# A change to a kernel

A Trainium2 kernel in Tile. Each change is traced through the code before it is run; then its result is given, and at the end why.

## The inputs

From the reference program:

~~~python
D_MODEL = 1024
BATCH = 1
SEQ = 128
DEPTH = 1
DEC_BATCH = 1
DEC_SEQ = 1024
PAST_LEN = 128
GRID_W = 64
MLA_HEADS = 8
Q_RANK = 384
KV_RANK = 256
NOPE_DIM = 64
ROPE_DIM = 32
MLA_V_DIM = 64
ROPE_BASE = 10000.0
Q_BLOCK = 128
MLA_SCALE = (NOPE_DIM + ROPE_DIM) ** -0.5
MLSTM_HEADS = 4
MLSTM_DK = 128
MLSTM_DV = 256
MLSTM_CHUNK = 64
FFN_HIDDEN = ((8 * D_MODEL // 3 + 255) // 256) * 256
EPS = 1e-6
IN_SIZES = (Q_RANK, KV_RANK, ROPE_DIM,
            MLSTM_HEADS * MLSTM_DK, MLSTM_HEADS * MLSTM_DK, MLSTM_HEADS * MLSTM_DV,
            4 * MLSTM_HEADS, MLSTM_HEADS * MLSTM_DV, 2 * D_MODEL)
N_IN = Q_RANK + KV_RANK + ROPE_DIM + 2 * MLSTM_HEADS * MLSTM_DK + 2 * MLSTM_HEADS * MLSTM_DV + 4 * MLSTM_HEADS + 2 * D_MODEL
kernel_name = "hybrid_mla_mlstm_diffusion_step"
~~~

The reference program's inputs, by name, type and shape:

~~~text
x_prompt: float32 [1, 128, 1024]
x_sample: float32 [1, 1024, 1024]
cache_ckv: float32 [1, 1, 128, 256]
cache_krope: float32 [1, 1, 128, 32]
state_C: float32 [1, 1, 2, 4, 256, 128]
state_n: float32 [1, 1, 2, 4, 128]
state_m: float32 [1, 1, 2, 4]
c: float32 [1, 1024]
c_ctx: float32 [1024]
w_mod: float32 [1, 1024, 6144]
b_mod: float32 [1, 6144]
g_norm_mix: float32 [1, 1024]
w_in: float32 [1, 1024, 5808]
b_gates: float32 [1, 16]
g_q_norm: float32 [1, 384]
w_uq: float32 [1, 384, 768]
g_kv_norm: float32 [1, 256]
w_ukv: float32 [1, 256, 1024]
g_mlstm_norm: float32 [1, 1024]
w_o_mla: float32 [1, 512, 1024]
w_o_mlstm: float32 [1, 1024, 1024]
w_out: float32 [1, 1024, 1024]
g_norm_ffn: float32 [1, 1024]
w_ffn_in: float32 [1, 1024, 5632]
w_ffn_out: float32 [1, 2816, 1024]
g_final: float32 [1024]
~~~

## The kernel

This version passes the check below. Parts that the changes do not touch are left out, as marked.

~~~python
import contextlib
import itertools
import numpy as np
import concourse.bass as bass
import concourse.tile as tile
from concourse import mybir
from concourse.masks import make_identity
F32 = mybir.dt.float32
R32 = mybir.dt.float32r
I32 = mybir.dt.int32
AF = mybir.ActivationFunctionType
ALU = mybir.AluOpType
# ... lines 13 to 15 left out
P = 128
D = 1024
# ... lines 18 to 20 left out
T = TP + TS
NCH = T // P
# ... lines 23 to 35 left out
FFN = 2816
NF = FFN // P
HK = NF // 2
# ... lines 39 to 43 left out
GT = T // 2
# ... lines 45 to 48 left out
class K:
# ... lines 50 to 53 left out
    def nm(self, s):
        self.n += 1
        return f"{s}_{self.n}"
# ... lines 57 to 68 left out
    def load_w(self, src, kt, w, bufs=None):
# ... lines 70 to 78 left out
    def mm3(self, out, lhs, rhs, first, last):
# ... lines 80 to 82 left out
        self.pe = mm(out, lhs[1], rhs[0], start=False, stop=last).ins
# ... lines 84 to 91 left out
    def rsqrt(self, ssq, width, n, pool):
# ... lines 93 to 98 left out
        for _ in range(3):
# ... lines 100 to 103 left out
    def row_rstd(self, rbc, acc, n, pool, pp, tag, chunks=CHUNKS):
        nc = self.nc
        for c0, cw in chunks:
# ... lines 107 to 109 left out
            for i in range(nt):
                nc.tensor.matmul(st[:, i:i + 1], acc[:, c0 + at[i]:c0 + at[i] + P], self.ones[:, 0:1],
# ... lines 112 to 121 left out
    def sq_acc(self, acc, x, first, pool, w=T, tag="sq", bufs=None):
        nc = self.nc
        if first:
            nc.scalar.activation(acc, x, AF.Square)
        else:
            s = pool.tile([P, w], F32, name=self.nm("sq"), tag=tag, bufs=bufs)
            nc.scalar.activation(s, x, AF.Square)
            nc.vector.tensor_add(acc, acc, s)
# ... lines 130 to 158 left out
    def dram(self):
# ... lines 160 to 178 left out
        self.d_g = t([NF, P, T], F32, name="d_g")
    V_GMIX, V_GFFN, V_GFIN, V_GML, V_GQ, V_GKV, V_BG = 0, 8, 16, 24, 32, 35, 37
    def wstream(self, specs, ahead=2, prime=False):
# ... lines 182 to 191 left out
        for i, (_, kt, w) in enumerate(specs):
# ... lines 193 to 195 left out
            self.last = self.hi(h, raws[i]), self.lo(l, raws[i], h)
# ... lines 197 to 199 left out
    def tick(self, n=1):
        while n and self.q:
# ... lines 202 to 208 left out
    def flush(self, keep=0):
        while len(self.stores) > keep:
            self.nc.sync.dma_start(*self.stores.pop(0))
    def drain(self):
        self.tick(10 ** 6)
    def rows(self, rbc, acc, n, pool, pp, tag):
        nc = self.nc
        W = acc.shape[-1]
# ... lines 217 to 219 left out
        for i in range(nt):
            nc.tensor.matmul(st[:, i:i + 1], acc[:, at[i]:at[i] + P], self.ones[:, 0:1], start=True, stop=True)
# ... lines 222 to 239 left out
    def inputs(self):
# ... lines 241 to 251 left out
        pp = self.pp = ps.enter_context(self.tc.tile_pool(name="ps1", bufs=1, space=PSUM, reuse_waits="tile"))
# ... lines 253 to 256 left out
        self.sp = mm.enter_context(self.pool("u"))
# ... lines 258 to 277 left out
    def start(self, vp):
        nc, a, pp = self.nc, self.a, self.pp
        es = contextlib.ExitStack()
        sp = es.enter_context(self.pool("s1"))
# ... lines 282 to 297 left out
        def gemv(b):
# ... lines 299 to 301 left out
            rows = sp.tile([2, 512], F32, name=self.nm("rows"), tag="rows", bufs=2)
# ... lines 303 to 317 left out
        def row(f):
# ... lines 319 to 321 left out
            for e in range(2):
                if e == 0 or f in (2, 3):
                    t = sp.tile([P, D], F32, name=self.nm("mj"), tag="mj")
# ... lines 325 to 335 left out
        acc, rbc = ar[:, 0], ar[:, 1]
# ... lines 337 to 340 left out
        def loadv(h, j):
# ... lines 342 to 348 left out
            self.last = self.hi(w[0], r), self.lo(w[1], r, w[0])
            wv[h, j] = [t.rearrange("p (k f) -> p k f", k=4) for t in w]
        def stats(j):
            c = slice(j * GT, (j + 1) * GT)
            for k in range(KD):
                self.sq_acc(acc[:, c], xv(k, j), k == 0, sp, GT, "sq", 2)
            for _ in self.rows(rbc[:, c], acc[:, c], D, sp, pp, "mm"):
                pass
# ... lines 357 to 453 left out
        for h in range(HM):
            for grp in (GA, GB):
                for k in range(KD):
# ... lines 457 to 462 left out
                    if h and grp is GA:
                        with self.tc.issue_after(self.last[0]), self.tc.issue_after(self.last[1]):
                            self.tick()
                    elif grp is GB:
                        with self.tc.issue_after(self.last[0]), self.tc.issue_after(self.last[1]):
# ... lines 468 to 470 left out
        for _ in pre:
            pass
# ... lines 473 to 502 left out
    def z_lat(self, x):
# ... lines 504 to 506 left out
        def lat_pair(names, ws, sq, acc):
            def dst(g):
# ... lines 509 to 511 left out
                return [R[nm][:, col(j, g)] for nm, _ in names for j in range(2)]
            def done(g):
                for nm, _ in names:
                    if nm == "sp":
                        nc.sync.dma_start(self.d_sp.rearrange("p (j t) -> p j t", j=2)[:, :, g * HT:(g + 1) * HT],
                                          R[nm].rearrange("p (j t) -> p j t", j=2)[:, :, g * HT:(g + 1) * HT])
                for i, nm in enumerate(sq):
                    for j in range(2):
                        self.sq_acc(acc[:, col(j, g)], R[nm][:, col(j, g)], i == 0, self.sp, HT, "u2", self.ub)
            self.pair(ws, x, (0, 1), dst, done, tick=2)
        acc = self.M(2, [P, T], "lacc")
        lat_pair((("zkv0", 0), ("zkv1", 1)), (a["w_zkv"][0], a["w_zkv"][1]), ("zkv0", "zkv1"), acc)
        self.push(self.norm([R["zkv0"], R["zkv1"]], acc, self.V_GKV, 0))
        lat_pair((("sp", 3), ("zq2", 4)), (a["w_sp"], a["w_zq"][2]), (), None)
        self.drain()
        acc = self.M(2, [P, T], "lacc")
        lat_pair((("zq0", 0), ("zq1", 1)), (a["w_zq"][0], a["w_zq"][1]), ("zq2", "zq0", "zq1"), acc)
        self.push(self.norm([R["zq0"], R["zq1"], R["zq2"]], acc, self.V_GQ, 2))
    def norm(self, zs, acc, off, row):
        nc = self.nc
        yield from self.rows(acc, acc, len(zs) * P, self.sp, self.pp, "mx")
        yield
        for f, z in enumerate(zs):
            nc.vector.scalar_tensor_tensor(z, z, self.vec[:, off + f:off + f + 1], acc, op0=ALU.mult, op1=ALU.mult)
# ... lines 536 to 539 left out
    def z_qk(self, h, x):
        nc, a, pp = self.nc, self.a, self.pp
        t = []
        def dst(g):
# ... lines 544 to 546 left out
        self.pair([a["w_q"][h], a["w_k"][h]], x, (0, 1), dst, lambda g: None, tick=2)
# ... lines 548 to 566 left out
    def z_big(self, p, x):
        nc = self.nc
        z = {}
        def dst(g):
            z[g] = self.M((0, 1)[g] if p % 2 else (3, 5)[g], [P, 2, 2, HT], "zo")
            return [z[g][:, i, j] for i in range(2) for j in range(2)]
        def done(g):
# ... lines 574 to 580 left out
        self.pair([self.a["w_big"][2 * p + i] for i in range(2)], x, (0, 1), dst, done, tick=1)
    def background(self):
# ... lines 583 to 590 left out
        def acc():
# ... lines 592 to 596 left out
        for i in range(32):
# ... lines 598 to 605 left out
            for n in range(2):
                acc()
# ... lines 608 to 616 left out
        acc()
# ... lines 618 to 636 left out
    def gates(self):
        nc, a, o, pp = self.nc, self.a, self.o, self.pp
        V, S = nc.vector, nc.scalar
        M = self.M(4, [P, T], "g")
# ... lines 641 to 645 left out
        I, F, A, U, L, Z, N, E = (g() for _ in range(8))
# ... lines 647 to 672 left out
        for r, st, _ in dirs:
# ... lines 674 to 676 left out
        for r, st, _ in dirs:
            V.tensor_tensor_scan(F[r][:, ::st], Z[r], I[r][:, ::st], NEG, op0=ALU.add, op1=ALU.max)
        nc.gpsimd.memset(GB, 0.0)
        for r, _, e in dirs:
# ... lines 681 to 711 left out
        for r, _, e in dirs:
# ... lines 713 to 753 left out
    def proj(self):
# ... lines 755 to 761 left out
        cc, cch, ccl = (self.sp.tile([P, 2, P], dt, name=n, tag="u2", bufs=self.ub)
# ... lines 763 to 768 left out
        for p in range(4):
# ... lines 770 to 781 left out
            t = self.sp.tile([P, TP], F32, name=self.nm("kc"), tag="u2", bufs=self.ub)
# ... lines 783 to 802 left out
        for b in range(2):
            zq = []
            for f in range(3):
                t = self.M(2 + f, [P, 2, GT], "zq", R32)
                zq.append((t[:, 0], t[:, 1]))
                for j in range(2):
                    zr = self.sp.tile([P, HT], F32, name=self.nm("zr"), tag="u2", bufs=self.ub)
# ... lines 810 to 827 left out
            def rope(p):
                nonlocal w
                t = self.stage()
                for i, (c0, cw) in enumerate(self.HC[:2]):
                    r = [self.sp.tile([P, HT], F32, name=self.nm("rp"), tag="u2", bufs=self.ub) for _ in range(2)]
# ... lines 833 to 845 left out
    def fill(self, n=1):
        with self.tc.issue_after(self.pe):
            for _ in range(n):
# ... lines 849 to 851 left out
    def z2(self, mm):
# ... lines 853 to 858 left out
        with self.pool("ml", side="right") as mp, self.tc.tile_pool(name="ps2", bufs=1, space=PSUM, reuse_waits="tile") as pp:
# ... lines 860 to 870 left out
            for i in range(-3, n + 1):
# ... lines 872 to 901 left out
                for w in side:
                    for _ in w if w is not head or i == n else ():
                        pass
# ... lines 905 to 927 left out
    def mfront(self, d, c, carried, second, S, E, Q, W):
# ... lines 929 to 932 left out
        last = c == (NCH - 1 if d == 0 else 1)
        K = None if last else h4(S[:, 1])
        def work():
# ... lines 936 to 941 left out
            if not last:
# ... lines 943 to 1057 left out
    def attention(self):
        tc, nc, a = self.tc, self.nc, self.a
        self.e3 = contextlib.ExitStack()
        pp = self.e3.enter_context(tc.tile_pool(name="ps3", bufs=1, space=PSUM, reuse_waits="tile"))
        with tc.tile_pool(name="at", bufs=1, reuse_waits="tile") as ap:
# ... lines 1063 to 1085 left out
            for _ in self.maxima(*units[0]):
                pass
# ... lines 1088 to 1090 left out
            for i, (h, b) in enumerate(units):
# ... lines 1092 to 1096 left out
                U = self.unit(h, b)
                if (h, b) == (HA - 1, 1):
                    self.early()
                for c in range(U["nc"]):
                    self.scores(U, c)
                    late.append((U, c))
                    for _ in range(2 if U["nc"] > 1 else 9):
                        next(nxt, None)
                    while len(late) > self.LAG:
# ... lines 1106 to 1119 left out
                    if n > N0:
                        p += NOM / (NS - N0)
                        while p >= 1:
# ... lines 1123 to 1125 left out
                for _ in nxt:
                    pass
# ... lines 1128 to 1130 left out
            tail = itertools.chain(self.om, self.first())
            while self.post:
                self.post = [g for g in self.post if next(g, 0)]
                next(tail, None)
            for _ in tail:
                pass
# ... lines 1137 to 1197 left out
    def maxima(self, h, b):
        nc, pp = self.nc, self.pp
        q, k, _ = self.sets[h % 2]
# ... lines 1201 to 1226 left out
    def scores(self, U, c):
        nc, ap = self.nc, self.ap
        q, k, _ = self.sets[U["h"] % 2]
# ... lines 1230 to 1257 left out
    def values(self, U, c):
# ... lines 1259 to 1261 left out
        if c == 0:
            while len(self.post) > 1:
                for _ in self.post.pop(0):
                    pass
# ... lines 1266 to 1304 left out
    def take(self, shape, name, dt=R32, pool=None):
        i = next(i for i, s in enumerate(self.slots) if pool is None or s[0].name == pool)
        s = self.slots.pop(i)
        t = s[0].tile(list(shape), dt, name=self.nm(name), tag=s[1])
        self.slot_of[id(t)] = s, t
        return t, s
    def free(self, s):
        self.slots.append(s)
    def merge(self):
# ... lines 1314 to 1319 left out
        y = [[[self.take([P, 4, HT], "y", F32) for _ in range(2)] for _ in range(2)] for _ in range(2)]
        self.out = {}
        self.builds = self.both(*(self.y_ops(g, y[g]) for g in (1, 0)))
        with pool("ma") as ap:
# ... lines 1324 to 1334 left out
            for f in range(KD):
# ... lines 1336 to 1339 left out
                for c in (2, 3, 0, 1):
# ... lines 1341 to 1344 left out
                    if f > 3 and (0, "T1") not in self.out:
                        next(self.builds)
            while (0, "T1") not in self.out:
                next(self.builds)
        self.e3.close()
        pp = self.pp = es.enter_context(tc.tile_pool(name="ps4", bufs=1, space=PSUM, reuse_waits="tile"))
# ... lines 1351 to 1353 left out
        self.sp = es.enter_context(pool("st"))
        self.slots += [(self.yt, f"t{i}") for i in range(6)]
        for k in range(KD):
            nc.vector.tensor_scalar(self.A2[:, k, :], self.mod2[:, 2, k, :], 1.0,
                                    self.vec[:, self.V_GFFN + k:self.V_GFFN + k + 1], op0=ALU.add, op1=ALU.mult)
        self.w_out()
    def both(self, *gens):
        gens = list(gens)
        while gens:
            for g in list(gens):
                if next(g, gens) is gens:
                    gens.remove(g)
                yield
    def room(self, n):
        while len(self.slots) < n:
            yield
    def operand(self, key, t, s=None):
        yield from self.room(2)
        (h, s0), (l, s1) = self.take([P, 4, HT], "xh"), self.take([P, 4, HT], "xl")
        self.hi(h, t)
        yield
        self.lo(l, t, h)
        self.out[key] = (h, l, (s0, s1))
        if s:
            self.free(s)
        yield
    def y_ops(self, g, B):
        sub = lambda o, x, y: self.nc.gpsimd.tensor_tensor(o, x, y, op=ALU.subtract)
        ((b11, s11), (b12, s12)), ((b21, s21), (b22, s22)) = B
        yield from self.operand((g, "B11"), b11)
        yield from self.room(1)
        t1, st1 = self.take([P, 4, HT], "t1", F32)
        sub(t1, b12, b11)
        self.free(s11)
        yield
        yield from self.operand((g, "T1"), t1)
        sub(t1, b22, t1)
        sub(b12, b22, b12)
        yield
        yield from self.operand((g, "T2"), t1)
        yield from self.operand((g, "T3"), b12, s12)
        sub(t1, b21, t1)
        yield from self.operand((g, "B22"), b22, s22)
        yield from self.operand((g, "B21"), b21, s21)
        yield from self.operand((g, "T4"), t1, st1)
    def operand_of(self, g, nm):
        n = 0
        while (g, nm) not in self.out:
            next(self.builds)
            n += 1
            assert n < 100, (g, nm, len(self.slots))
        return self.out[g, nm]
    def wo_w(self):
        nc, a = self.nc, self.a
        steps = [(w, p) for w, _ in self.WO for p in range(0, KD // 2, 2)]
        raws = []
        def load(i):
            w, p = steps[i]
            if w[0] == "A":
                f, c = p + 4 * (int(w[1]) - 1), 512 * (int(w[2]) - 1)
                src = a["w_o"][f:f + 2, :, c:c + 512]
            else:
                src = self.d_wo[p:p + 2, int(w[1]) - 1]
            t = self.wp.tile([P, 2, 512], F32, name=self.nm("wr"), tag="wr", bufs=self.wb[0])
            nc.sync.dma_start(t, src.rearrange("q p c -> p q c"))
            raws.append(t)
        load(0)
        load(1)
        for i in range(len(steps)):
            if i + 2 < len(steps):
                load(i + 2)
            r = raws.pop(0)
            for q in range(2):
                t = self.wp.tile([P, 2, 4, P], R32, name=self.nm("wo"), tag="wo", bufs=self.wb[1])
                x = r[:, q].rearrange("p (k f) -> p k f", k=4)
                self.hi(t[:, 0], x)
                self.lo(t[:, 1], x, t[:, 0])
                yield t
    WO = (("A11", "B11"), ("S1", "T1"), ("S2", "T2"), ("S3", "T3"), ("S4", "B22"), ("A12", "B21"), ("A22", "T4"))
    def w_out(self):
# ... lines 1434 to 1440 stand in the diff
        X = {}
        def xload(i):
            e, j = {3: (1, 1), 4: (0, 1), 5: (0, 0), 6: (1, 0)}[i]
            for g in range(2):
                X[i, g] = self.take([P, 4, HT], "xt", F32)
                c = g * GT + j * HT
                nc.sync.dma_start(X[i, g][0], a["xT"][4 * e:4 * e + 4, :, c:c + HT].rearrange("f p t -> p f t"))
        def step(i, g, p, b):
            D = blk[g]
            d = [D[q][0][:, p] if q in D else None for q in range(4)]
            if i < 2:
                nc.scalar.copy(d[i], b)
            elif i == 2:
                add(d[2], d[0], b)
                G.tensor_tensor(d[1], d[1], d[2], op=ALU.add)
            else:
                q = {3: 3, 4: 1, 5: 0, 6: 2}[i]
                add(d[q], d[1] if i == 3 else d[q], b)
                if i == 3:
                    add(d[2], d[2], b)
                e, j = q // 2, q % 2
                f, c = p + 4 * e, g * GT + j * HT
                self.residual(d[q], d[q], X[i, g][0][:, p], self.mod2[:, 0, f], c, HT)
                r = acc[g][:, j * HT:(j + 1) * HT]
                if i in (3, 5) and p == 0:
                    nc.scalar.activation(r, d[q], AF.Square)
                else:
                    s = sp.tile([P, HT], F32, name=self.nm("sq"), tag="u2", bufs=self.ub)
                    nc.scalar.activation(s, d[q], AF.Square)
                    G.tensor_tensor(r, r, s, op=ALU.add)
                nc.sync.dma_start(self.d_x1[f, :, c:c + HT], d[q])
        def half(g, j):
            self.row_rstd(acc[g][:, j * HT:(j + 1) * HT], acc[g][:, j * HT:(j + 1) * HT], D, sp, pp, "m6", chunks=[(0, HT)])
            self.ready2.add((g, j))
        for i, (_, nm) in enumerate(self.WO):
            ops = [self.operand_of(g, nm) for g in range(2)]
            if i < 4:
                for g in range(2):
                    blk[g][i] = self.take([P, 4, HT], "x1", F32)
            if 2 <= i < 6:
                xload(i + 1)
            w = {}
            for g, p in [(g, p) for p in range(4) for g in range(2)] if i < 6 else [(g, p) for g in range(2) for p in range(4)]:
                if p not in w:
                    w[p] = next(ws)
                b = self.bank(pp, "mm")[:, :HT]
                h, l, _ = ops[g]
                for k in range(4):
                    self.mm3(b, (w[p][:, 0, k], w[p][:, 1, k]), (h[:, k], l[:, k]), k == 0, k == 3)
                step(i, g, p, b)
                next(self.builds, None)
                if i == 6 and p == 3:
                    half(g, 0)
            for g in range(2):
                for s in ops[g][2]:
                    self.free(s)
                if i > 2:
                    self.free(X.pop((i, g))[1])
# ... lines 1499 to 1505 stand in the diff
        def modulate(e, j):
            while (g, j) not in self.ready2:
                yield
            x, t0 = D[2 * e + j][0], g * GT + j * HT
            r = acc[:, j * HT:(j + 1) * HT].unsqueeze(1).broadcast_to([P, 4, HT])
            nc.vector.tensor_mul(x, x, r)
            yield
            for p in range(4):
                k = 4 * e + p
                for lo, hi, s in ((t0, min(t0 + HT, TP), 0), (max(t0, TP), t0 + HT, 1)):
                    if lo < hi:
                        c = slice(lo - t0, hi - t0)
                        nc.scalar.activation(x[:, p, c], x[:, p, c], AF.Identity, bias=self.mod2[:, 1, k, s:s + 1],
                                             scale=self.A2[:, k, s:s + 1])
                if p % 2:
                    yield
        ((b12, s12), (b11, s11)), ((b22, s22), (b21, s21)) = (D[0], D[1]), (D[2], D[3])
        yield from modulate(0, 1)
        yield from self.operand((g, "h11"), b11)
        yield from modulate(1, 1)
        yield from self.operand((g, "h21"), b21)
        yield from modulate(0, 0)
        yield from self.room(1)
        t1, st1 = self.take([P, 4, HT], "t1", F32)
        sub(t1, b12, b11)
        self.free(s11)
        yield
        yield from self.operand((g, "t1"), t1)
        yield from modulate(1, 0)
        sub(t1, b22, t1)
        sub(b12, b22, b12)
        yield from self.operand((g, "t2"), t1)
        yield from self.operand((g, "t3"), b12, s12)
        sub(t1, b21, t1)
        self.free(s21)
        yield from self.operand((g, "h22"), b22, s22)
        yield from self.operand((g, "t4"), t1, st1)
    def residual(self, out, p, x, g, c0, cw):
        nc = self.nc
        for lo, hi, j in ((c0, min(c0 + cw, TP), 0), (max(c0, TP), c0 + cw, 1)):
            if lo < hi:
                c = slice(lo - c0, hi - c0)
                nc.vector.scalar_tensor_tensor(out[:, c], p[:, c], g[:, j:j + 1], x[:, c],
                                               op0=ALU.mult, op1=ALU.add)
    ORDER = (("A11", "B11"), ("S2", "T2"), ("S1", "T1"), ("S3", "T3"), ("A12", "B21"), ("S4", "B22"), ("A22", "T4"))
    EARLY = (("A11", "B11"), ("A12", "B21"), ("S1", "T1"), ("S2", "T2"), ("S3", "T3"), ("S4", "B22"), ("A22", "T4"))
    def w_ops(self, ra, ru, order):
        nc, wp = self.nc, self.wp
        G = nc.gpsimd
        a11, a12, a21, a22 = ra[:, 0:4], ra[:, 4:8], ru[:, 0:4], ru[:, 4:8]
        s = lambda: wp.tile([P, 4, P], F32, name=self.nm("ws"), tag="ws", bufs=3)
        def split(src):
            t = wp.tile([P, 2, 4, P], R32, name=self.nm("wo"), tag="wo", bufs=self.wb[1])
            self.ea = self.hi(t[:, 0], src)
            self.lo(t[:, 1], src, t[:, 0])
            return t
        s1, s2 = s(), s()
        G.tensor_tensor(s1, a21, a22, op=ALU.add)
        G.tensor_tensor(s2, s1, a11, op=ALU.subtract)
        src = {"A11": a11, "A12": a12, "A22": a22, "S1": s1, "S2": s2}
        for w, _ in order:
            if w in ("S3", "S4"):
                src[w] = s()
                G.tensor_tensor(src[w], *((a11, a21) if w == "S3" else (a12, s2)), op=ALU.subtract)
            yield split(src[w])
    def pair(self, src, x, groups, dst, done, free=None, tick=0, order=ORDER):
        nc, sp = self.nc, self.sp
        r = []
        for a in src:
            t = self.wp.tile([P, KD, P], F32, name=self.nm("wr"), tag="wr", bufs=self.wb[0])
            self.ld = nc.sync.dma_start(t, a.rearrange("p (k f) -> p k f", k=KD)).ins
            r.append(t)
        m1, u2, d = {}, {}, {}
        def add(*args):
            self.ev = nc.vector.tensor_add(*args).ins
        for i, w in enumerate(self.w_ops(*r, order)):
            nm = order[i][1]
            for g in groups:
                h, l = x(nm, g)
                b = self.bank(self.pp, "mm")[:, :HT]
                for k in range(4):
                    self.mm3(b, (w[:, 0, k], w[:, 1, k]), (h[:, k], l[:, k]), k == 0, k == 3)
                if nm == "B11":
                    m1[g] = sp.tile([P, HT], F32, name=self.nm("m1"), tag="u2", bufs=self.ub)
                    nc.scalar.copy(m1[g], b)
                    continue
                if g not in d and nm != "T2":
                    d[g] = dst(g)
                if nm == "T2":
                    u2[g] = sp.tile([P, HT], F32, name=self.nm("u2"), tag="u2", bufs=self.ub)
                    add(u2[g], m1[g], b)
                    if order is self.EARLY:
                        nc.gpsimd.tensor_tensor(d[g][1], d[g][1], u2[g], op=ALU.add)
                elif nm == "T1":
                    if order is self.EARLY:
                        nc.scalar.copy(d[g][1], b)
                    else:
                        add(d[g][1], u2[g], b)
                elif nm == "T3":
                    add(d[g][2], u2[g], b)
                    add(d[g][3], d[g][1], b)
                elif nm == "B21":
                    add(d[g][0], m1[g], b)
                elif nm == "B22":
                    add(d[g][1], d[g][1], b)
                else:
                    add(d[g][2], d[g][2], b)
                    done(g)
            if free:
# ... lines 1615 to 1621 stand in the diff
        def dst(g):
            t[g] = [sp.tile([P, GT], F32, name=self.nm(n), tag=n, bufs=m) for n, m in (("sa", 2), ("uu", 3))]
            return [y[:, j * HT:(j + 1) * HT] for y in t[g] for j in (1, 0)]
        def done(g):
            sa, uu = t[g]
            nc.scalar.activation(sa, sa, AF.Silu)
# ... lines 1628 to 1644 stand in the diff
        slots = []
        if tiles is None:
            tiles, slots = zip(*(self.take([P, 1024], "pr", F32) for _ in range(2)))
        tr, ts = (t.rearrange("p (a c) -> p a c", a=4) for t in tiles)
        for p in range(KD // 2):
            for c0 in range(0, n * P, 256):
                m = min(256, n * P - c0)
                with self.tc.issue_after(self.ld) if slots else contextlib.nullcontext():
                    for f in range(2):
                        nc.sync.dma_start(tr[:, 2 * f:2 * f + 2, :m], src(p, f).rearrange("p (h c) -> p h c", h=2)[:, :, c0:c0 + m])
                yield
                a11, a12, a21, a22 = (tr[:, i, :m] for i in range(4))
                s1, s2, s3, s4 = (ts[:, i, :m] for i in range(4))
                G.tensor_tensor(s1, a21, a22, op=ALU.add)
                G.tensor_tensor(s2, s1, a11, op=ALU.subtract)
                yield
                G.tensor_tensor(s3, a11, a21, op=ALU.subtract)
                G.tensor_tensor(s4, a12, s2, op=ALU.subtract)
                nc.sync.dma_start(dst[p][:, :, c0:c0 + m].rearrange("s p c -> p s c"), ts[:, :, :m])
                yield
        for s in slots:
            self.free(s)
    KS = ((0, 4), (4, 4), (8, 3))
    def out_ops(self, g):
        nc = self.nc
        G = nc.gpsimd
        B = {}
        def room(n):
# ... lines 1673 to 1678 stand in the diff
                t, s = self.take([P, n, HT], "gr", F32)
                c = g * GT + j * HT
                nc.sync.dma_start(t, self.d_g[i * HK + k0:i * HK + k0 + n, :, c:c + HT].rearrange("k p t -> p k t"))
                B[i, j].append((t, s))
        def split(name, x, last=False):
            o = []
            for (t, s), (k0, n) in zip(x, self.KS):
                yield from room(2)
                (h, s0), (l, s1) = self.take([P, n, HT], "xh"), self.take([P, n, HT], "xl")
                self.hi(h, t)
                self.lo(l, t, h)
                o.append((h, l, s0, s1))
                if last:
                    self.free(s)
                yield
            self.out[g, name] = o
        def sub(o, x, y, free=None):
            for (a, _), (b, _), (c, _) in zip(o, x, y):
                G.tensor_tensor(a, b, c, op=ALU.subtract)
                if free:
                    self.free(free.pop(0)[1])
                yield
        yield from load(0, 0)
        yield
        yield from split("B11", B[0, 0])
        yield from load(0, 1)
        yield from room(3)
        t1 = [self.take([P, n, HT], "t1", F32) for k0, n in self.KS]
        yield from sub(t1, B[0, 1], B[0, 0], list(B[0, 0]))
        yield from split("T1", t1)
        yield from load(1, 1)
        yield from sub(t1, B[1, 1], t1)
        yield from load(1, 0)
        yield from split("T2", t1)
        yield from sub(B[0, 1], B[1, 1], B[0, 1])
        yield from split("T3", B[0, 1], True)
        yield from sub(t1, B[1, 0], t1)
        yield from split("B21", B[1, 0], True)
        yield from split("B22", B[1, 1], True)
        yield from split("T4", t1, True)
    OUT = (("A11", "B11"), ("S1", "T1"), ("S2", "T2"), ("S3", "T3"), ("A12", "B21"), ("S4", "B22"), ("A22", "T4"))
    def out_w(self):
        nc, a = self.nc, self.a
        steps = [(w, p) for _ in range(2) for w, _ in self.OUT for p in range(KD // 2)]
        raws = []
        def load(i):
            w, p = steps[i]
            if w[0] == "A":
                src = a["w_fo"][2 * p + int(w[1]) - 1][:, (int(w[2]) - 1) * HK * P:int(w[2]) * HK * P]
            else:
                src = self.d_w[p, int(w[1]) - 1]
            r = []
            for k0, n in ((0, 8), (8, 3)):
                t = self.wp.tile([P, n * P], F32, name=self.nm("wr"), tag="wr", bufs=self.wb[0])
                nc.sync.dma_start(t, src[:, k0 * P:(k0 + n) * P])
                r.append(t)
            raws.append(r)
        load(0)
        for i in range(len(steps)):
            if i + 1 < len(steps):
                load(i + 1)
            o = []
            r = raws.pop(0)
            for e, (k0, n) in enumerate(self.KS):
                x = (r[0][:, :512], r[0][:, 512:], r[1])[e]
                t = self.wp.tile([P, 2, n * P], R32, name=self.nm("wo"), tag="wo", bufs=self.wb[1])
                self.hi(t[:, 0], x)
                self.lo(t[:, 1], x, t[:, 0])
                o += [(t[:, 0, k * P:(k + 1) * P], t[:, 1, k * P:(k + 1) * P]) for k in range(n)]
            yield o
    def ffn_out(self):
        nc, sp, pp = self.nc, self.sp, self.pp
        add = nc.vector.tensor_add
        ws = self.out_w()
        for g in range(2):
            acc = sp.tile([P, GT], F32, name=self.nm("acc"), tag="uu", bufs=3)
            D = {}
            def final(j):
                rbc = sp.tile([P, HT], F32, name=self.nm("rbc"), tag="uu", bufs=3)
                self.row_rstd(rbc, acc[:, j * HT:(j + 1) * HT], KD * P, sp, pp, "m6", chunks=[(0, HT)])
                for p in range(KD // 2):
                    for e in range(2):
                        x = D[p][0][:, 2 * e + j]
                        f = self.V_GFIN + 2 * p + e
                        nc.vector.scalar_tensor_tensor(x, x, self.vec[:, f:f + 1], rbc, op0=ALU.mult, op1=ALU.mult)
                    c = g * GT + j * HT
                    (nc.sync if g else nc.scalar).dma_start(self.o["yT"][2 * p:2 * p + 2, :, c:c + HT].rearrange("f p t -> p f t"), D[p][0][:, j::2])
            def done(p, e, j):
                f, c = 2 * p + e, g * GT + j * HT
                x1 = sp.tile([P, HT], F32, name=self.nm("x1"), tag="sa", bufs=2)
                nc.sync.dma_start(x1, self.d_x1[f, :, c:c + HT])
                x = D[p][0][:, 2 * e + j]
                self.residual(x, x, x1, self.mod2[:, 3, f], c, HT)
                self.sq_acc(acc[:, j * HT:(j + 1) * HT], x, p == 0 and e == j, sp, HT, "u2", self.ub)
            for i, (_, nm) in enumerate(self.OUT):
                n = 0
                while (g, nm) not in self.out:
                    next(self.builds)
                    n += 1
                    assert n < 100, (g, nm, len(self.slots))
                X = self.out.pop((g, nm))
                if i == 0:
                    D = {p: self.take([P, 4, HT], "d", F32) for p in range(KD // 2)}
                self.reserve = KD // 2 if g == 0 and i > 4 else 0
                for p in range(KD // 2):
                    w = next(ws)
                    b = self.bank(pp, "mm")[:, :HT]
                    k = 0
                    for (h, l, _, _), (k0, n) in zip(X, self.KS):
                        for q in range(n):
                            self.mm3(b, w[k], (h[:, q], l[:, q]), k == 0, k == HK - 1)
                            k += 1
                    d = [D[p][0][:, q] for q in range(4)]
                    if i < 2:
                        nc.scalar.copy(d[i], b)
                    elif i == 2:
                        add(d[2], d[0], b)
                        add(d[1], d[1], d[2])
                    elif i == 3:
                        add(d[2], d[2], b)
                        add(d[3], d[1], b)
                        done(p, 1, 1)
                    elif i == 4:
                        add(d[0], d[0], b)
                        done(p, 0, 0)
                    elif i == 5:
                        add(d[1], d[1], b)
                        done(p, 0, 1)
                    else:
                        add(d[2], d[2], b)
                        done(p, 1, 0)
                    for _ in range(2):
                        if not (g == 0 and i < 5 and (1, "B11") in self.out):
                            next(self.builds, None)
                for h, l, s0, s1 in X:
                    self.free(s0)
                    self.free(s1)
                if i == 5:
                    final(1)
# ... lines 1818 to 1829 stand in the diff
                self.out = {}
# ... lines 1831 to 1837 stand in the diff
def build(tc, a, o):
    K(tc, a, o).build()
def _blocks(w, cols):
    k = w.shape[0] // P
    return [np.ascontiguousarray(w[:, c].reshape(k, P, -1).transpose(1, 0, 2)).reshape(P, -1) for c in cols]
def layout(inp):
    g = {k: np.asarray(v) for k, v in inp.items()}
    f = np.float32
    d = {}
    x = np.concatenate([g["x_prompt"][0], g["x_sample"][0]], 0)
    d["xT"] = x.T.reshape(KD, P, T)
    d["cT"] = np.stack([g["c_ctx"], g["c"][0]], 1).reshape(KD, P, 2).transpose(1, 0, 2)
    wm = g["w_mod"][0]
    d["wm1"] = np.stack([np.concatenate([wm[:, c:c + 256], wm[:, D + c:D + c + 256]], 1).reshape(2, 4, P, 512)
                         .transpose(0, 2, 1, 3).reshape(2, P, 2048) for c in range(0, 768, 256)])
    d["wm3"] = np.stack([wm[:, c:c + P].T for k in range(6, KD) for c in (k * P, D + k * P)])
    d["wm2"] = wm[:, 2048:].T.reshape(32, P, D)
    d["cR"] = np.stack([g["c_ctx"], g["c"][0]])
    d["b_mod"] = g["b_mod"][0].reshape(48, P).T
    vec = np.zeros((P, 64), f)
    for off, v in ((0, g["g_norm_mix"][0]), (8, g["g_norm_ffn"][0]), (16, g["g_final"]), (24, g["g_mlstm_norm"][0]),
                   (32, g["g_q_norm"][0]), (35, g["g_kv_norm"][0])):
        vec[:, off:off + v.size // P] = v.reshape(-1, P).T
    bg = g["b_gates"][0]
    sel, selT = np.zeros((NR, 17), f), np.zeros((8, NR), f)
    for e in range(2):
        for h in range(HM):
            for c in range(NCH):
                r = 64 * e + 9 * h + c
                vec[r, 37], vec[r, 38] = bg[4 * e + h], bg[8 + 4 * e + h]
                sel[r, c if e == 0 or c == 0 else 9 - c] = 1.0
                sel[r, 9 + 4 * e + h] = selT[4 * e + h, r] = 1.0
    d["sel"], d["selT"] = sel, selT
    d["vec"] = vec
    w = g["w_in"][0]
    o = np.cumsum([0, QR, KVR, ROPE, HM * DK, HM * DK, HM * DV, 4 * HM, HM * DV, 2 * D])
    zq, zkv, kpe, mq, mk, mv, gt, mo, br = [w[:, o[i]:o[i + 1]] for i in range(9)]
    swap = np.arange(ROPE) ^ 8
    sp = np.zeros((D, P), f)
    sp[:, 0:8] = gt[:, 0:8]
    sp[:, 32:40] = gt[:, 8:16]
    sp[:, 64:96] = kpe
    sp[:, 96:128] = kpe[:, swap]
    tiles = lambda m, n=P: np.stack(_blocks(m, [slice(i, i + n) for i in range(0, m.shape[1], n)]))
    d["w_sp"] = tiles(sp)[0]
    d["w_q"], d["w_k"], d["w_v"] = tiles(mq), tiles(mk), tiles(mv, DV)
    d["w_zq"], d["w_zkv"] = tiles(zq), tiles(zkv)
    d["w_big"] = tiles(np.concatenate([mo, br], 1))
    uq = g["w_uq"][0].reshape(QR, HA, QK)
    d["w_uqn"] = tiles(uq[:, :, :NOPE].reshape(QR, HA * NOPE))
    d["w_uqr"] = tiles(np.concatenate([uq[:, :, NOPE:].reshape(QR, 2, P), uq[:, :, NOPE + swap].reshape(QR, 2, P)], 2)
                       .reshape(QR, 512), 256)
    ukv = g["w_ukv"][0].reshape(KVR, HA, NOPE + AV)
    d["w_uk"] = tiles(ukv[:, :, :NOPE].reshape(KVR, HA * NOPE))
    d["w_uv"] = tiles(ukv[:, :, NOPE:].reshape(KVR, HA * AV), 256)
    d["c_ckv"] = g["cache_ckv"][0, 0].T.reshape(2, P, TP).transpose(1, 0, 2)
    d["row"] = np.stack([np.ones(NK, f), np.zeros(NK, f)])[None]
    d["c_kr"] = g["cache_krope"][0, 0].T
    sc = np.zeros((P, 8, VW), f)
    sc[:, :, :DV] = g["state_C"][0, 0].reshape(8, DV, DK).transpose(2, 0, 1)
    sc[:, :, DV] = g["state_n"][0, 0].reshape(8, DK).T
    d["st_C"] = sc
    d["st_m"] = g["state_m"][0, 0].reshape(8, 1)
    d["w_oa"], d["w_om"], d["w_o"] = tiles(g["w_o_mla"][0]), tiles(g["w_o_mlstm"][0]), tiles(g["w_out"][0])
    wf = tiles(g["w_ffn_in"][0])
    d["w_ff"] = wf.reshape(2, NF, P, -1).transpose(1, 0, 2, 3).reshape(2 * NF, P, -1)
    d["w_fo"] = tiles(g["w_ffn_out"][0])
    i = np.arange(P)
    neg = np.zeros((P, 2, P), f)
    neg[:, 0][i[:, None] > i[None, :]] = NEG
    neg[:, 1][i[:, None] < i[None, :]] = NEG
    d["neg"] = neg
    half = ROPE // 2
    inv = np.power(f(10000.0), -np.arange(0, half, 2, dtype=f) / f(half)).astype(f)
    t = np.arange(TS)
    ang = np.stack([(t // 64).astype(f)[:, None] * inv, (t % 64).astype(f)[:, None] * inv], 1)
    cs, sn = np.cos(ang), np.sin(ang)
    rope = np.zeros((2, ROPE, T), f)
    rope[0, :, :TP] = 1.0
    rope[0, :, TP:] = np.concatenate([cs, cs], 2).reshape(TS, ROPE).T
# ... lines 1918 to 1939 left out
~~~

## The check

Each version is built for the chip and then run in the instruction-level simulator with its race detector on. The run must end, and the outputs must be finite and agree with the reference within bounds. A version can fail by a data race, a semaphore race, a deadlock, NaN or inf, wrong values, a read of memory that it has not written, or a refusal by the build. The simulator fills memory that was never written with NaN and refuses most reads of bytes that still belong to an earlier tile. Tile gives a tile its slot at its first write; tiles of one tag take their slots in the order in which the code first writes them, while other ready work may be reordered; a deadlock over slots is found when the kernel is built. The race detector takes semaphore waits and drains, with what follows from them, as order. Queue order serves between TensorE's matmuls and transposes, except in the row-tile case below; on another engine it does not order a compute instruction's write after an earlier compute instruction's read, whatever the distance. It also counts as data races, when nothing orders them, two engines on one PSUM bank and 32-partition quadrant, reads included; two matmuls from different row tiles of one tiling mode into one bank and quadrant; and two Pool instructions in which different Q7 cores both read or both write the same 16 partitions, the cores being counted from each operand's start partition. A wait on an engine's compute instruction covers its earlier compute instructions. Most reads of SBUF or PSUM bytes last written under another tensor's name are refused, padding included.

## Change 1, to the kernel above

~~~diff
--- before.py
+++ after.py
@@ -1434,7 +1434,8 @@
         nc, a, sp, pp = self.nc, self.a, self.sp, self.pp
         add, G = nc.vector.tensor_add, nc.gpsimd
         ws = self.wo_w()
-        acc = [sp.tile([P, GT], F32, name=self.nm("acc"), tag="uu", bufs=3) for _ in range(2)]
+        t, self.acc = self.take([P, 2, GT], "acc", F32)
+        acc = [t[:, g] for g in range(2)]
         blk = [{} for _ in range(2)]
         self.h2 = [{}, {}]
         self.ready2 = set()
@@ -1499,7 +1500,7 @@
             if i == 4:
                 for g in range(2):
                     half(g, 1)
-                self.builds = itertools.chain(self.builds, self.both(*(self.h2_ops(g, blk[g], acc[g]) for g in range(2))))
+                self.builds = itertools.chain(self.builds, *(self.h2_ops(g, blk[g], acc[g]) for g in range(2)))
     def h2_ops(self, g, D, acc):
         nc = self.nc
         sub = lambda o, x, y: nc.gpsimd.tensor_tensor(o, x, y, op=ALU.subtract)
@@ -1615,7 +1616,7 @@
                 free(nm)
             self.tick(tick)
     H2 = {"B11": "h11", "B21": "h21", "B22": "h22", "T1": "t1", "T2": "t2", "T3": "t3", "T4": "t4"}
-    def ffn_in(self, p):
+    def ffn_in(self, p, groups):
         nc, sp = self.nc, self.sp
         t = {}
         last = p == NF - 1
@@ -1628,17 +1629,16 @@
             nc.gpsimd.tensor_tensor(uu, uu, sa, op=ALU.mult)
             nc.sync.dma_start(self.d_g[p, :, g * GT:(g + 1) * GT], uu)
         def x(nm, g):
-            if p:
-                return self.h2[g][nm]
-            self.h2[g][nm] = self.operand_of(g, self.H2[nm])
+            if nm not in self.h2[g]:
+                self.h2[g][nm] = self.operand_of(g, self.H2[nm])
             next(self.builds, None)
-            return self.h2[g][nm][:2]
+            return self.h2[g][nm]
         def free(nm):
             for g in range(2):
                 for s in self.h2[g][nm][2]:
                     self.free(s)
-        self.pair([self.a["w_ff"][2 * p + i] for i in range(2)], lambda nm, g: x(nm, g)[:2], (0, 1), dst, done,
-                  free=free if last else None, tick=2 if last else 1, order=self.ORDER if p else self.EARLY)
+        self.pair([self.a["w_ff"][2 * p + i] for i in range(2)], lambda nm, g: x(nm, g)[:2], groups, dst, done,
+                  free=free if last else None, tick=2 if last else 1, order=self.EARLY if p == 0 and groups == (0,) else self.ORDER)
     def prep(self, src, n, dst, tiles=None):
         nc = self.nc
         G = nc.gpsimd
@@ -1673,6 +1673,8 @@
             while len(self.slots) < n + self.reserve:
                 yield
         def load(i, j):
+            while i and not self.whole:
+                yield
             yield from room(3)
             B[i, j] = []
             for k0, n in self.KS:
@@ -1818,12 +1820,16 @@
             final(0)
             for p in range(KD // 2):
                 self.free(D[p][1])
-    PREP = 2
+    NA = 7
+    PREP = 9
     def ffn(self):
         a = self.a
         self.q = []
-        for p in range(NF):
-            if p == self.PREP:
+        for p, g in [(p, (g,)) for g in range(2) for p in range(self.NA)] + [(p, (0, 1)) for p in range(self.NA, NF)]:
+            if p == self.PREP and len(g) == 2:
+                for _ in self.builds:
+                    pass
+                self.free(self.acc)
                 self.push(self.prep(lambda p, f: a["w_fo"][2 * p + f], HK, self.d_w))
             if p == NF - 1:
                 self.drain()
@@ -1831,7 +1837,9 @@
                 self.reserve = KD // 2
                 self.builds = itertools.chain(self.out_ops(0), self.out_ops(1))
                 self.push(self.builds)
-            self.ffn_in(p)
+            self.whole = False
+            self.ffn_in(p, g)
+        self.whole = True
         self.ffn_out()
         self.es.close()
         self.e2.close()
~~~

### Trace

1. Hunks in order.
 - `w_out`: the two `acc` tiles (tag "uu") become one slot tile `[P, 2, GT]`, with the slot kept in `self.acc`.
 - The chain of `h2_ops` runs group 0, then group 1, instead of alternating through `both`.
 - `ffn_in` gains `groups`; `x` fills `self.h2` on first use and always advances `self.builds`; EARLY is used only for p = 0 with groups (0,).
 - `load` in `out_ops` waits on `self.whole` when i = 1.
 - `ffn` runs p = 0..6 for group 0, p = 0..6 for group 1, then 7..21 for both. PREP moves from 2 to 9, with a drain of `builds` and `free(self.acc)` before it.

2. Shape of the new acc. T = 128 + 1024 = 1152, GT = 576 and HT = 288. `[P, 2, 576]` is 1152 fp32 per partition, and `[P, 4, HT]` is also 1152. The slot fits exactly. `acc[g]` is `t[:, g]`, sliced to `[P, HT]` as before; VectorE, ScalarE, Pool and the matmul may all read an SBUF fp32 tile.

3. Who writes acc first? At i = 3, p = 0 the line `nc.scalar.activation(r, d[q], AF.Square)` covers j = 1 of each g; at i = 5, p = 0 it covers j = 0. `half(g, 1)` follows i = 4 and `half(g, 0)` follows i = 6, p = 3. All four quarters are written before they are read, under the new tile's name.

4. How many slots exist? The total N comes from left-out lines, but the passing version bounds it: 2 groups × 7 operands × 2 = 28 slots are held when `prep` does two unguarded `take` calls at p = 2. Hence N is at least 30.

5. Does `w_out`, with one slot fewer, run out? Its `take` calls are unguarded.
 - Start, per group: b12, b21, b22, t1, B11 (2), T1 (2) = 8, so 16 in all; acc makes 17.
 - i = 0: `x1` 19; four steps per group reach T2 and the first half of T3: 27; freeing B11 gives 23.
 - i = 1: `x1` 25; T3's finish frees s12: 23; B22 27, then 25; B21 29; freeing T1 gives 25.
 - i = 2: `x1` 27, `xload(3)` 29; B21's finish gives 27; T4 would reach 31, but `room(2)` makes one group wait until the other frees t1. It ends at 29, and freeing T2 gives 25.
 - i = 3: 27, then 29; freeing T3 and X gives 23. i = 4: 25, then 19. i = 5: 21, with h11 23, then 17.
 No unguarded take exceeds 30.

6. Does sequential `h2_ops` fit? Group 0 ends with 14 held. For group 1, with acc counted:
 - before t3: 14 + 8 + (b12, b22, b21, t1) 4 + 1 = 27, taking 29;
 - before h22: 14 + 10 + 2 + 1 = 27, taking 29;
 - before t4: 14 + 12 + 1 + 1 = 28, taking exactly 30, then 29 when t1 is freed.
 The wait in `room` always ends at N = 30. s11, s12, s21 and s22 are each freed once.

7. Could `modulate` wait for ever? `ready2` holds (0,1) and (1,1) after i = 4. (0,0) and (1,0) come from `half(g, 0)` inside i = 6. The chain is appended at i = 4, and during i = 5 and 6 it is advanced only by `next(self.builds, None)`, so group 0 waiting there merely yields. The blocks it edits in place are final by then: D[3] at i = 3, D[1] at i = 4, D[0] at i = 5, D[2] at i = 6.

8. Group 0, p = 0: EARLY asks B11, B21, T1, T2, T3, B22, T4. Production is h11, h21, t1, t2, t3, h22, t4, which matches. Group 1, p = 0 uses ORDER and asks T2 second. `operand_of` advances until it exists; a whole `h2_ops` is about 27 yields, below the assert at 100, and the 7 calls in each p have mostly run it already. The 3-tuple in `self.h2` keeps `free(nm)` valid, and both callers take `[:2]`.

9. `pair` for one group. With ORDER, B11 writes m1 and T2 writes u2 from m1. T1 calls `dst` and writes d[1]; T3 writes d[2] and d[3]; B21 writes d[0]; B22 and T4 add; `done` follows T4. With EARLY, d[1] is written by the T1 copy before Pool adds u2. Every destination is written before it is read. Weights are reloaded per group, and `uu` with three buffers no longer carries two long-lived acc tiles, so it is looser.

10. Is every `d_g[p, :, g-half]` written once? Groups (0,) and (1,) cover p = 0..6, and (0, 1) covers 7..21. Yes.

11. Does the freed acc slot get reused too early? `for _ in self.builds: pass` precedes `self.free(self.acc)`, so every `modulate` read of acc is already in the code. `builds` is exhausted by p = 7, and this drain cannot spin. `prep` then has 30 − 28 = 2 slots. Its 4 × 6 × 3 = 72 yields meet 7 ticks per trip over p = 9..20, 84 in all, and `drain()` closes the remainder.

12. At p = 21, `x` now advances `out_ops` too. Could it read unwritten `d_g`? `load(0, j)` reads rows 0..10, all stored. `load(1, j)` reads rows 11..21, including row 21 not yet stored; `while i and not self.whole: yield` holds it until after `ffn_in`. `drain()` runs before that generator is pushed, so it does not spin on the guard. `room` adds `reserve` = 4, leaving D its four slots, and ffn_out runs with `whole` True.

13. Ordering: every new access goes through Tile tiles, whose dependencies give the semaphores; Pool operands all start at partition 0; matmul banks and tile shapes are as they were. No queue-order assumption is added.

14. Weighing: nothing found fails. The riskiest access is the acc slot under the t4 operand, which needs exactly 30 slots; the two `pr` takes beside 28 operands close that. The remaining risk lies in left-out slot set-up and scheduling, so the forecast is a pass.

Verdict before the run: it passes the check (chance of passing: 83 in 100).

### Result

The version passed the check.

## Why change 1 passed

A near version produced NaN or inf:

~~~text
NonfiniteError: d_g_94 has 36864 nan elements, 33.33333333333333%
~~~

From that version to this one:

~~~diff
--- before.py
+++ after.py
@@ -1674,4 +1674,6 @@
                 yield
         def load(i, j):
+            while i and not self.whole:
+                yield
             yield from room(3)
             B[i, j] = []
@@ -1836,5 +1838,7 @@
                 self.builds = itertools.chain(self.out_ops(0), self.out_ops(1))
                 self.push(self.builds)
+            self.whole = False
             self.ffn_in(p, g)
+        self.whole = True
         self.ffn_out()
         self.es.close()
~~~

The place most likely to break is the read of `d_g` at p = 21. There `self.builds` is the `out_ops` chain, and the changed `x` runs `next(self.builds, None)` on every call. That is 14 advances for two groups, on top of 7 × `tick=2`. In the earlier kernel `x` returned at once for p > 0, so only the 14 ticks advanced the chain. The waits in `room` likely kept those from reaching `load(1, 1)`.

`load(1, j)` reads rows 11 to 21 in the chunks of `KS`, and row 21 is stored only in this trip's `done`. Tile takes its dependencies from the order in which the code issues accesses, so a load issued before that store has no write to wait for.

The near version lacks `while i and not self.whole:` with its `yield`, and the two settings of `self.whole`. Its message fits exactly: 36864 is 128 × 288, one row for one half, and a third of a 3-row load. The chunk `(8, 3)` at i = 1 covers rows 19, 20 and 21, of which only 21 was unwritten. The message does not name the load; the match is by arithmetic.

With the guard, the loads for i = 1 are issued only after the last `ffn_in`. The rule, that the simulator fills never-written memory with NaN, comes from the check's text.

On a chip. No chip run of this version is shown, and a pass in the simulator leaves that open.

The trace in hindsight. No step that bears on the result proved false; step 8's "both callers" is a miscount, as only the lambda in `ffn_in` calls `x`. Step 12 decided it: row 21 is not yet stored, the guard holds `load(1, j)`, and `drain()` runs before the guarded generator is pushed. The near run confirms that. Step 14 ranked the acc slot as riskiest, whereas the run without the guard failed on the `d_g` read, which step 12 had closed.

The counts recompute: 17 slots after acc, at most 30 with T4, 28 + 2 before t4, 27 yields per `h2_ops`, and 72 yields of `prep` against 84 ticks. Steps 4 to 6 rest on N of at least 30, inferred because the slot set-up is left out; the pass shows that the slots sufficed, not the value of N. Step 11 rests on the partly left-out `tick`.

To carry over. When a change makes a background generator advance more often, check each DRAM load in it against the store that must be issued first, row by row in the last trip, and find the line that holds the load back.
